# Early routing of the first expert: a separate top-2 test, running count and gather for expert 0 ahead of the full MoE routing

A Trainium2 kernel in raw Bass, reviewed for correctness before it was run.

## The reference

~~~python
import math
import jax, jax.numpy as jnp
from jax import lax
import numpy as np
D_MODEL = 1024
BATCH = 1
SEQ = 256
DEPTH = 2
EPS = 1e-6
RET_HEADS = 4
RET_DK = 128
RET_DV = 128
RET_CHUNK = 128
ROPE_BASE = 10000.0
DA_PATTERNS = ((128, 1), (512, 4), (2048, 16))
DA_HEADS_PER_GROUP = 4
DA_HEADS = DA_HEADS_PER_GROUP * len(DA_PATTERNS)
DA_DH = 64
ML_HEADS = 4
ML_DK = 64
ML_DV = 128
ML_CHUNK = 128
ML_CONV = 4
D_FF = 2816
N_EXPERTS = 8
TOP_K = 2
D_FF_EXPERT = 3584
SPLIT_SIZES = (RET_HEADS * RET_DK, RET_HEADS * RET_DK, RET_HEADS * RET_DV, RET_HEADS * RET_DV,
               DA_HEADS * DA_DH, DA_HEADS * DA_DH, DA_HEADS * DA_DH,
               ML_HEADS * ML_DK, ML_HEADS * ML_DK, ML_HEADS * ML_DV, ML_HEADS * ML_DV, ML_HEADS, ML_HEADS,
               D_MODEL, D_MODEL, D_MODEL)
P_IN = sum(SPLIT_SIZES)
kernel_name = 'hybrid_gated_retention_dilattn_mlstm_moe'
def rms_norm(x, w):
    xf = x.astype(jnp.float32)
    y = xf * lax.rsqrt(jnp.mean(xf * xf, axis=-1, keepdims=True) + EPS)
    return (y * w.astype(jnp.float32)).astype(x.dtype)
def head_rms(x, w):
    xf = x.astype(jnp.float32)
    return xf * lax.rsqrt(jnp.mean(xf * xf, axis=-1, keepdims=True) + EPS) * w.astype(jnp.float32)
def rotary(x, pos):
    half = x.shape[-1] // 2
    inv = jnp.power(ROPE_BASE, -jnp.arange(half, dtype=jnp.float32) / half)
    ang = pos.astype(jnp.float32)[:, None] * inv[None, :]
    cos = jnp.cos(ang)[None, :, None, :]
    sin = jnp.sin(ang)[None, :, None, :]
    xf = x.astype(jnp.float32)
    x1, x2 = xf[..., :half], xf[..., half:]
    return jnp.concatenate([x1 * cos - x2 * sin, x1 * sin + x2 * cos], axis=-1)
def to_chunks(t, c):
    b, s = t.shape[:2]
    t = t.reshape((b, s // c, c) + t.shape[2:])
    return jnp.swapaxes(jnp.swapaxes(t, 0, 1), 2, 3)
def from_chunks(t):
    t = jnp.swapaxes(jnp.swapaxes(t, 2, 3), 0, 1)
    b, n, c = t.shape[:3]
    return t.reshape((b, n * c) + t.shape[3:])
def retention(q, k, v):
    B, S, H, DK = q.shape
    DV = v.shape[-1]
    C = RET_CHUNK
    q = q.astype(jnp.float32)
    k = k.astype(jnp.float32) * (DK ** -0.5)
    v = v.astype(jnp.float32)
    log_gamma = jnp.log1p(-jnp.exp2(-5.0 - jnp.arange(H, dtype=jnp.float32)))
    idx = jnp.arange(C, dtype=jnp.float32)
    rel = idx[:, None] - idx[None, :]
    intra = jnp.where(rel >= 0, jnp.exp(log_gamma[:, None, None] * jnp.maximum(rel, 0.0)), 0.0)
    q_dec = jnp.exp(log_gamma[:, None] * (idx + 1.0))[None, :, :, None]
    k_dec = jnp.exp(log_gamma[:, None] * (C - 1.0 - idx))[None, :, :, None]
    c_dec = jnp.exp(log_gamma * C)[None, :, None, None]
    def step(state, blk):
        qb, kb, vb = blk
        scores = jnp.einsum('bhik,bhjk->bhij', qb, kb) * intra
        out = (jnp.einsum('bhij,bhjv->bhiv', scores, vb)
               + jnp.einsum('bhik,bhkv->bhiv', qb, state) * q_dec)
        state = state * c_dec + jnp.einsum('bhjk,bhjv->bhkv', kb * k_dec, vb)
        return state, out
    state0 = jnp.zeros((B, H, DK, DV), jnp.float32)
    _, out = lax.scan(step, state0, (to_chunks(q, C), to_chunks(k, C), to_chunks(v, C)))
    return from_chunks(out)
def dilated_group(q, k, v, window, dilation):
    B, S, Hg, Dh = q.shape
    M = window // dilation
    L = -(-S // dilation)
    L = -(-L // M) * M
    nb = L // M
    S_pad = L * dilation
    def to_sub(t):
        t = jnp.pad(t, ((0, 0), (0, S_pad - S), (0, 0), (0, 0)))
        t = t.reshape(B, L, dilation, Hg, Dh).transpose(0, 2, 3, 1, 4)
        return t.reshape(B, dilation, Hg, nb, M, Dh)
    def with_prev(t):
        prev = jnp.pad(t[:, :, :, :-1], ((0, 0), (0, 0), (0, 0), (1, 0), (0, 0), (0, 0)))
        return jnp.concatenate([prev, t], axis=4)
    qs = to_sub(q)
    kk = with_prev(to_sub(k))
    vv = with_prev(to_sub(v))
    s = jnp.einsum('brhnqd,brhnkd->brhnqk', qs, kk) * (Dh ** -0.5)
    qi = jnp.arange(M)[:, None]
    kj = jnp.arange(2 * M)[None, :]
    dist = qi + M - kj
    band = (dist >= 0) & (dist <= M)
    first = (jnp.arange(nb)[:, None, None] == 0) & (kj[None] < M)
    valid = band[None] & jnp.logical_not(first)
    s = jnp.where(valid, s, -jnp.inf)
    m = jnp.max(s, axis=-1, keepdims=True)
    p = jnp.exp(s - m)
    l = jnp.sum(p, axis=-1, keepdims=True)
    o = jnp.einsum('brhnqk,brhnkd->brhnqd', p, vv) / l
    lse = (m + jnp.log(l))[..., 0]
    o = o.reshape(B, dilation, Hg, L, Dh).transpose(0, 3, 1, 2, 4).reshape(B, S_pad, Hg, Dh)[:, :S]
    lse = lse.reshape(B, dilation, Hg, L).transpose(0, 3, 1, 2).reshape(B, S_pad, Hg)[:, :S]
    return o, lse
def dilated_attention(q, k, v):
    outs, lses = [], []
    for g, (window, dilation) in enumerate(DA_PATTERNS):
        sl = slice(g * DA_HEADS_PER_GROUP, (g + 1) * DA_HEADS_PER_GROUP)
        o, lse = dilated_group(q[:, :, sl], k[:, :, sl], v[:, :, sl], window, dilation)
        outs.append(o)
        lses.append(lse)
    outs = jnp.stack(outs, axis=0)
    w = jax.nn.softmax(jnp.stack(lses, axis=0), axis=0)
    return jnp.sum(w[..., None] * outs, axis=0)
def causal_dwconv(x, w):
    K, ch = w.shape
    return lax.conv_general_dilated(x, w[:, None, :].astype(x.dtype), window_strides=(1,),
                                    padding=((K - 1, 0),), dimension_numbers=('NWC', 'WIO', 'NWC'),
                                    feature_group_count=ch)
def mlstm(q, k, v, i_pre, f_pre):
    B, S, H, DK = q.shape
    DV = v.shape[-1]
    C = ML_CHUNK
    q = q.astype(jnp.float32)
    k = k.astype(jnp.float32) * (DK ** -0.5)
    v = v.astype(jnp.float32)
    ig = i_pre.astype(jnp.float32)
    logf = jax.nn.log_sigmoid(f_pre.astype(jnp.float32))
    causal = jnp.tril(jnp.ones((C, C), dtype=bool))
    def step(carry, blk):
        Cm, nm, mm = carry
        qb, kb, vb, ib, fb = blk
        b = jnp.cumsum(fb, axis=-1)
        D = jnp.where(causal, b[..., :, None] - b[..., None, :] + ib[..., None, :], -jnp.inf)
        inter = b + mm[..., None]
        m = jnp.maximum(inter, jnp.max(D, axis=-1))
        Dw = jnp.exp(D - m[..., None])
        wi = jnp.exp(inter - m)
        s = jnp.einsum('bhid,bhjd->bhij', qb, kb) * Dw
        num = jnp.einsum('bhij,bhjv->bhiv', s, vb) + wi[..., None] * jnp.einsum('bhid,bhdv->bhiv', qb, Cm)
        den = jnp.sum(s, axis=-1) + wi * jnp.einsum('bhid,bhd->bhi', qb, nm)
        h = num / jnp.maximum(jnp.abs(den), jnp.exp(-m))[..., None]
        m_new = m[..., -1]
        wk = jnp.exp(b[..., -1:] - b + ib - m_new[..., None])
        wc = jnp.exp(b[..., -1] + mm - m_new)
        Cm = wc[..., None, None] * Cm + jnp.einsum('bhj,bhjd,bhjv->bhdv', wk, kb, vb)
        nm = wc[..., None] * nm + jnp.einsum('bhj,bhjd->bhd', wk, kb)
        return (Cm, nm, m_new), h
    carry0 = (jnp.zeros((B, H, DK, DV), jnp.float32), jnp.zeros((B, H, DK), jnp.float32),
              jnp.zeros((B, H), jnp.float32))
    _, out = lax.scan(step, carry0, (to_chunks(q, C), to_chunks(k, C), to_chunks(v, C),
                                     to_chunks(ig, C), to_chunks(logf, C)))
    return from_chunks(out)
def hybrid_mixer(h, w_in, ret_norm_w, da_q_norm_w, da_k_norm_w, ml_conv_w, ml_i_bias, ml_f_bias,
                 ml_norm_w, w_br_ret, w_br_da, w_br_ml, w_out, pos):
    B, S, _ = h.shape
    dt = h.dtype
    z = h @ w_in
    offsets = np.cumsum(np.array(SPLIT_SIZES))[:-1].tolist()
    (rq, rk, rv, rg, dq, dk, dv, mq, mk, mv, mo, mi, mf, g_ret, g_da, g_ml) = jnp.split(z, offsets, axis=-1)
    r_out = retention(rotary(rq.reshape(B, S, RET_HEADS, RET_DK), pos),
                      rotary(rk.reshape(B, S, RET_HEADS, RET_DK), pos),
                      rv.reshape(B, S, RET_HEADS, RET_DV))
    r_out = head_rms(r_out, ret_norm_w.reshape(RET_HEADS, RET_DV)).reshape(B, S, RET_HEADS * RET_DV)
    o_ret = (r_out * jax.nn.silu(rg.astype(jnp.float32))).astype(dt)
    qa = head_rms(dq.reshape(B, S, DA_HEADS, DA_DH), da_q_norm_w)
    ka = head_rms(dk.reshape(B, S, DA_HEADS, DA_DH), da_k_norm_w)
    va = dv.reshape(B, S, DA_HEADS, DA_DH).astype(jnp.float32)
    o_da = dilated_attention(qa, ka, va).reshape(B, S, DA_HEADS_PER_GROUP * DA_DH).astype(dt)
    qk = jax.nn.silu(causal_dwconv(jnp.concatenate([mq, mk], axis=-1), ml_conv_w))
    mq_c, mk_c = jnp.split(qk, 2, axis=-1)
    m_out = mlstm(mq_c.reshape(B, S, ML_HEADS, ML_DK), mk_c.reshape(B, S, ML_HEADS, ML_DK),
                  mv.reshape(B, S, ML_HEADS, ML_DV), mi + ml_i_bias, mf + ml_f_bias)
    m_out = head_rms(m_out, ml_norm_w.reshape(ML_HEADS, ML_DV)).reshape(B, S, ML_HEADS * ML_DV)
    o_ml = (m_out * jax.nn.sigmoid(mo.astype(jnp.float32))).astype(dt)
    y = (jax.nn.sigmoid(g_ret) * (o_ret @ w_br_ret)
         + jax.nn.sigmoid(g_da) * (o_da @ w_br_da)
         + jax.nn.sigmoid(g_ml) * (o_ml @ w_br_ml))
    return y @ w_out
def swiglu(h, w_gate, w_up, w_down):
    return (jax.nn.silu(h @ w_gate) * (h @ w_up)) @ w_down
def moe_swiglu(h, w_router, b_router, w_gate, w_up, w_down):
    B, S, D = h.shape
    ht = h.reshape(B * S, D)
    logits = (ht @ w_router).astype(jnp.float32) + b_router.astype(jnp.float32)
    top_v, top_i = lax.top_k(logits, TOP_K)
    probs = jax.nn.softmax(top_v, axis=-1)
    gates = jnp.sum(jax.nn.one_hot(top_i, N_EXPERTS, dtype=jnp.float32) * probs[..., None], axis=1)
    out = jnp.zeros((B * S, D), jnp.float32)
    for e in range(N_EXPERTS):
        a = jax.nn.silu(ht @ w_gate[e]) * (ht @ w_up[e])
        out = out + gates[:, e:e + 1] * (a @ w_down[e]).astype(jnp.float32)
    return out.astype(h.dtype).reshape(B, S, D)
def setup_inputs(seed: int = 0) -> dict:
    key = jax.random.key(seed)
    ks = jax.random.split(key, 24)
    f32 = jnp.float32
    def nrm(k, shape, scale):
        return jax.random.normal(k, shape, f32) * scale
    n_dense = (DEPTH + 1) // 2
    n_moe = DEPTH // 2
    ret_w = RET_HEADS * RET_DV
    da_out = DA_HEADS_PER_GROUP * DA_DH
    ml_w = ML_HEADS * ML_DV
    return {
        'x': nrm(ks[0], (BATCH, SEQ, D_MODEL), 1.0),
        'norm1_w': 1.0 + nrm(ks[1], (DEPTH, D_MODEL), 0.05),
        'w_in': nrm(ks[2], (DEPTH, D_MODEL, P_IN), D_MODEL ** -0.5),
        'ret_norm_w': 1.0 + nrm(ks[3], (DEPTH, ret_w), 0.05),
        'da_q_norm_w': 1.0 + nrm(ks[4], (DEPTH, DA_DH), 0.05),
        'da_k_norm_w': 1.0 + nrm(ks[5], (DEPTH, DA_DH), 0.05),
        'ml_conv_w': nrm(ks[6], (DEPTH, ML_CONV, 2 * ML_HEADS * ML_DK), ML_CONV ** -0.5),
        'ml_i_bias': nrm(ks[7], (DEPTH, ML_HEADS), 0.1),
        'ml_f_bias': jnp.linspace(3.0, 6.0, ML_HEADS, dtype=f32)[None, :] + nrm(ks[8], (DEPTH, ML_HEADS), 0.1),
        'ml_norm_w': 1.0 + nrm(ks[9], (DEPTH, ml_w), 0.05),
        'w_br_ret': nrm(ks[10], (DEPTH, ret_w, D_MODEL), ret_w ** -0.5),
        'w_br_da': nrm(ks[11], (DEPTH, da_out, D_MODEL), da_out ** -0.5),
        'w_br_ml': nrm(ks[12], (DEPTH, ml_w, D_MODEL), ml_w ** -0.5),
        'w_out': nrm(ks[13], (DEPTH, D_MODEL, D_MODEL), D_MODEL ** -0.5),
        'norm2_w': 1.0 + nrm(ks[14], (DEPTH, D_MODEL), 0.05),
        'ffn_w_gate': nrm(ks[15], (n_dense, D_MODEL, D_FF), D_MODEL ** -0.5),
        'ffn_w_up': nrm(ks[16], (n_dense, D_MODEL, D_FF), D_MODEL ** -0.5),
        'ffn_w_down': nrm(ks[17], (n_dense, D_FF, D_MODEL), D_FF ** -0.5),
        'moe_w_router': nrm(ks[18], (n_moe, D_MODEL, N_EXPERTS), D_MODEL ** -0.5),
        'moe_b_router': nrm(ks[19], (n_moe, N_EXPERTS), 0.01),
        'moe_w_gate': nrm(ks[20], (n_moe, N_EXPERTS, D_MODEL, D_FF_EXPERT), D_MODEL ** -0.5),
        'moe_w_up': nrm(ks[21], (n_moe, N_EXPERTS, D_MODEL, D_FF_EXPERT), D_MODEL ** -0.5),
        'moe_w_down': nrm(ks[22], (n_moe, N_EXPERTS, D_FF_EXPERT, D_MODEL), D_FF_EXPERT ** -0.5),
    }
def reference(x, norm1_w, w_in, ret_norm_w, da_q_norm_w, da_k_norm_w, ml_conv_w, ml_i_bias, ml_f_bias,
              ml_norm_w, w_br_ret, w_br_da, w_br_ml, w_out, norm2_w, ffn_w_gate, ffn_w_up, ffn_w_down,
              moe_w_router, moe_b_router, moe_w_gate, moe_w_up, moe_w_down):
    pos = jnp.arange(x.shape[1], dtype=jnp.int32)
    for layer in range(DEPTH):
        h = rms_norm(x, norm1_w[layer])
        x = x + hybrid_mixer(h, w_in[layer], ret_norm_w[layer], da_q_norm_w[layer], da_k_norm_w[layer],
                             ml_conv_w[layer], ml_i_bias[layer], ml_f_bias[layer], ml_norm_w[layer],
                             w_br_ret[layer], w_br_da[layer], w_br_ml[layer], w_out[layer], pos)
        h = rms_norm(x, norm2_w[layer])
        j = layer // 2
        if layer % 2 == 0:
            x = x + swiglu(h, ffn_w_gate[j], ffn_w_up[j], ffn_w_down[j])
        else:
            x = x + moe_swiglu(h, moe_w_router[j], moe_b_router[j], moe_w_gate[j], moe_w_up[j], moe_w_down[j])
    return x
_drawn_inputs = setup_inputs
def setup_inputs(seed=0):
    import zlib
    import numpy as np
    out = dict(_drawn_inputs(seed))
    spreads = {}
    factors = {'da_q_norm_w': 7.983, 'da_k_norm_w': 4.295, 'ml_i_bias': 64.0, 'moe_b_router': 3.716}
    for name, (base, spread) in spreads.items():
        noise = np.random.default_rng([zlib.crc32(name.encode()), seed]).standard_normal(out[name].shape)
        drawn = base * np.exp(spread * noise) if base else spread * noise
        out[name] = __import__('jax').numpy.asarray(drawn.astype(out[name].dtype))
    for name, factor in factors.items():
        out[name] = (out[name] * factor).astype(out[name].dtype)
    return out
~~~

## The kernel before

This version passed the check below.

Parts that the change does not touch are left out, as marked.

~~~python
from contextlib import ExitStack
import math
import numpy as np
import concourse.bass as bass
from concourse import mybir
F32 = mybir.dt.float32
F32R = mybir.dt.float32r
I32 = mybir.dt.int32
ALU = mybir.AluOpType
ACT = mybir.ActivationFunctionType
AX = mybir.AxisListType.X
P = 128
D = 1024
KD = D // P
S = 256
TT = S // P
DEPTH = 2
EPS = 1e-6
RH, RDV = 4, 128
GROUPS = ((128, 1), (512, 4), (2048, 16))
NG = len(GROUPS)
GH, DH = 4, 64
NH = NG * GH
MH, MDK, MDV = 4, 64, 128
TAPS = 4
FF = 2816
NE, FE = 8, 3584
C = 512
SLOT = 4 * C
KH = KD // 2
BLK = 3 * P
GATES = 2 * MH
IN_DV_END = 2048 + 3 * NH * DH
IN_QK = IN_DV_END
IN_MV = IN_QK + 2 * MH * MDK
IN_GATES = IN_MV + 2 * MH * MDV
IN_G = IN_GATES + 2 * MH
P_IN = IN_G + 3 * D
Z_RV, Z_RG, Z_DQ = 1024, 1536, 2048
Z_DK = Z_DQ + NH * DH
Z_DV = Z_DK + NH * DH
Z_MV = IN_DV_END
Z_MO = Z_MV + MH * (MDV + 1)
Z_G = Z_MO + MH * MDV
ZW = Z_G + 3 * D
RING_B, RING_L = 6, 3
ROUND = 6
N_LOOP = 8
N_G = 6
S_TAIL = 2 + 2 * (N_LOOP + 3 + N_G)
A_HEAD = 4 + 2 * (N_LOOP + 3 + 2)
A_TAIL = (0, 4, 5, 1, 0, 4, 5, 1, 0)
A_SLOTS = 2 + 2 * N_LOOP + 6 + 2 * N_G + 2 + 1 + 2 + 4
F_CHUNKS = FF // C
F_SLOTS = 6 * (F_CHUNKS + 1)
F_TILES = TT * (F_CHUNKS + 1)
F_SUMS = 2 * TT * F_CHUNKS
ROT_STEPS = 4
EXTRA = 5
ITEMS = NE + EXTRA
FEW = 3
ORDER_OF = (3, 0, 4, 1, 5, 6)
FEW_IDS = (0, 2, 4)
HC = P // 2
QC = P // 4
CAP = 3 * QC
E_SLOTS = 46
PLACES = 20
S_G, S_U, S_D = (0, 16), (8, 28), (24, 36, 40)
E_WIDE = (4 * C, FE - 4 * C)
LAST_PLACE = (7 * E_SLOTS) % PLACES
# ... lines 72 to 80 left out
RAW_A = _raw_places()
MIXER_USES = [max(seen for p, seen, _ in RAW_A.values() if p == place) for place in range(2)]
CONST = {}
SMALL = {}
# ... lines 85 to 90 left out
N_CONST = _place(CONST, [("ident", P), ("rot", 2 * TT * 64), ("decay", RH * BLK), ("damask", NG * BLK),
                         ("mlmask", BLK), ("tri", P), ("ones", P), ("iota", P), ("sel", MH * P)])
N_SMALL = _place(SMALL, [("norm1", DEPTH * KD), ("norm2", DEPTH * KD), ("retn", DEPTH * 4), ("mln", DEPTH * 4),
                         ("qn", DEPTH), ("kn", DEPTH), ("conv", DEPTH * 4 * TAPS), ("ib", DEPTH), ("fb", DEPTH),
                         ("rb", NE), ("gates", DEPTH * KD * 8), ("router", KD * NE)])
def build(nc, a):
    with ExitStack() as ctx:
        home = {}
        def sb(name, shape, dt=F32):
            home[name] = (nc.sbuf_base + 31) // 32 * 32
            return ctx.enter_context(nc.sbuf_tensor("sb_" + name, shape, dt))
        def over(place, name, shape, dt, at=0):
            return nc.alloc_sbuf_tensor_at("sb_" + name, shape, dt, offset=home[place] + at)
        def sem(name):
            return ctx.enter_context(nc.semaphore(name))
# ... lines 106 to 125 left out
        ps = ctx.enter_context(nc.psum_tensor("ps", [P, 8, 512], F32))
        ml_rows = nc.dram_tensor("ml_rows_dram", [MH, S], F32).ap()
# ... lines 128 to 141 left out
        zf = z[:, :, :].rearrange("p t n -> p (t n)")
        ident, tri, ones, iota = con("ident"), con("tri"), con("ones"), con("iota")
        rot = con("rot").rearrange("p (t f d) -> p t f d", t=TT, f=2)
        decay = con("decay").rearrange("p (h n) -> p h n", h=RH)
        damask = con("damask").rearrange("p (g n) -> p g n", g=NG)
        mlmask = con("mlmask")
        def stat(at, n):
            return st[:, at:at + n]
        ss2, rstd2 = stat(0, 2), stat(2, 2)
        ccol = stat(20, 8).rearrange("p (t h) -> p t h", t=TT)
        emcol = stat(28, 8)
        rss, rrs = stat(36, 8), stat(44, 8)
        mss, mrs, mden = stat(52, 8), stat(60, 8), stat(68, 8)
        dss = stat(76, 48).rearrange("p (t n) -> p t n", t=TT)
        drs = stat(124, 48).rearrange("p (t n) -> p t n", t=TT)
        dneg = stat(172, 24).rearrange("p (g t h) -> p g t h", g=NG, t=TT)
        dl = stat(196, 24).rearrange("p (g t h) -> p g t h", g=NG, t=TT)
        dco = stat(220, 24).rearrange("p (g t h) -> p g t h", g=NG, t=TT)
        dtmp = stat(244, 8)
        lg = stat(252, 16).rearrange("p (t n) -> p t n", t=TT)
        m1 = stat(268, 16).rearrange("p (t n) -> p t n", t=TT)
        m2 = stat(284, 16).rearrange("p (t n) -> p t n", t=TT)
        rt = stat(300, 16).rearrange("p (t n) -> p t n", t=TT)
        v12 = stat(316, 8).rearrange("p (t n) -> p t n", t=TT)
        posx = stat(324, 16).rearrange("p (t n) -> p t n", t=TT)
        slotg = stat(360, 2 * TT).rearrange("p (c t) -> p c t", c=2)
        cnt, rank = stat(372, 8), stat(388, 8)
        eidf = stat(396, 16)
        selx = stat(412, 8)
        rtmp = stat(420, 16).rearrange("p (t n) -> p t n", t=TT)
        ssh = stat(436, 2 * TT).rearrange("p (h t) -> p h t", h=2)
        blk2 = w2[:, :].rearrange("p (h n) -> p h n", h=4)
        blkz = z[:, :, 0:2 * BLK].rearrange("p t (h n) -> p t h n", h=2)
# ... lines 175 to 180 left out
        row_parts = [rows[:, 0, :], rows[:, 1, :]] + [w4a[0:MH, c, TAPS - 1:] for c in range(4)]
        gate_cols = stat(252, TT * GATES).rearrange("p (t g) -> p t g", t=TT)
        ringb = zf[:, 0:RING_B * SLOT].rearrange("p (r n) -> p r n", r=RING_B)
        spare = zf[:, RING_B * SLOT:]
        y_sb = z[:, :, Z_G:Z_G + D]
        act_sb = spare[:, 0:TT * C].rearrange("p (t n) -> p t n", t=TT)
        sil_sb = spare[:, TT * C:2 * TT * C].rearrange("p (t n) -> p t n", t=TT)
        at_decay = CONST["decay"][0]
        at_rank = CONST["mlmask"][0]
        def ranked(at, n):
            return const[:, at_rank + at:at_rank + at + n]
        places_of = ranked(0, 3 * NE)
        room, runs, key = ranked(24, NE), ranked(32, NE), ranked(40, NE)
        fewer = ranked(48, (NE - 1) * (NE - 1)).rearrange("p (a b) -> p a b", b=NE - 1)
        order_all = ranked(100, NE)
        order = order_all[:, 1:]
        sums = ranked(108, 3 * 2 * NE).rearrange("p (s n) -> p s n", n=2 * NE)
        late_of, third, two = ranked(160, NE), ranked(168, NE), ranked(176, NE)
        found = const[:, at_decay + SLOT:at_decay + SLOT + ITEMS * 3 * NE].rearrange("p (i n) -> p i n", n=3 * NE)
        ysb = const[:, at_decay + SLOT:at_decay + SLOT + D].rearrange("p (b n) -> p b n", b=2)
        at_rot = CONST["rot"][0]
        pick = const[:, at_rot:at_rot + TT * CAP].rearrange("p (t n) -> p t n", t=TT)
        known = const[:, at_rot + TT * CAP:at_rot + TT * CAP + len(ORDER_OF) * NE].rearrange("p (i n) -> p i n", n=NE)
        order_of = stat(440, len(ORDER_OF))
        weighted_pick = con("sel").rearrange("p (t c n) -> p t c n", t=TT, c=2)
        second_pick = z[:, :, Z_DQ:Z_DQ + S].rearrange("p t (c n) -> p t c n", c=2)
        half_z = [z[:, t, c:c + SLOT] for c in (Z_DQ + S, Z_G + 2 * C, Z_MV, 0) for t in range(TT)]
        out_lanes = [(1 * (A_SLOTS + F_SLOTS) + S_TAIL + 6 + n) % RING_L for n in range(3)]
        place = [const[:, at_decay:at_decay + SLOT], *half_z[0:2], raw_heads[:, :], *half_z[2:], ringa1[:, :], ringa0[:, :],
                 *(w[:, k, :] for k in out_lanes for w in (raw_whi, raw_wlo)), raw_hlo[:, :], raw_hhi[:, :]]
        ml_value = z[:, :, Z_MV:Z_MO].rearrange("p t (h n) -> p t h n", n=MDV + 1)
        ml_sum = ps[:, 4:8, 0:2 * (MDV + 1)].rearrange("p b (c n) -> p b c n", n=MDV + 1)
        router = router_w[:, :].rearrange("p (k c e) -> p k c e", c=2, e=NE)
        logit_rows, fold = w4a[0:2 * NE, 0, 0:S], stat(340, NE)[0:2 * NE]
        raw_a = [sem(f"raw_a{i}") for i in range(6)]
        raw_b = [sem(f"raw_b{i}") for i in range(RING_B)]
        raw_e = [*(sem(f"raw_e{i}") for i in range(PLACES - RING_B - 4)), *raw_b, *raw_a[2:]]
        hi_done = sem("hi_done")
        split = sem("split")
        narrow_hi, narrow_lo = sem("narrow_hi"), sem("narrow_lo")
        total_in, mean_ok, root_ok, half_ok = sem("total_in"), sem("mean_ok"), sem("root_ok"), sem("half_ok")
        used = sem("used")
        ident_in, consts_in, x_in, out_done = sem("ident_in"), sem("consts_in"), sem("x_in"), sem("out_done")
# ... lines 224 to 238 left out
        rqk_t, rqk_sb, rsc_mm, rsc_sb, rpv_mm, rpv_sq, ro_out = (
            sem(n) for n in ("rqk_t", "rqk_sb", "rsc_mm", "rsc_sb", "rpv_mm", "rpv_sq", "ro_out"))
        dsq, dsum, dn_ok = sem("dsq"), sem("dsum"), sem("dn_ok")
        dqk_t, dqk_sb, dsc_mm, dsc_sb, dexp, dp_t, dp_sb, dpv_mm, dpv_sb = (
            sem(n) for n in ("dqk_t", "dqk_sb", "dsc_mm", "dsc_sb", "dexp", "dp_t", "dp_sb", "dpv_mm", "dpv_sb"))
        dln, dlse, dwt, do_out = sem("dln"), sem("dlse"), sem("dwt"), sem("do_out")
        ml_stored, spread_in, mdw_in, mdw, msc_mm, msc_sb, mpv_mm, mh_sb, msq, mo_out = (
            sem(n) for n in ("ml_stored", "spread_in", "mdw_in", "mdw", "msc_mm", "msc_sb", "mpv_mm", "mh_sb", "msq", "mo_out"))
        ot_t, ot_hi, ot_lo, br_half, br_out = (sem(n) for n in ("ot_t", "ot_hi", "ot_lo", "br_half", "br_out"))
        sig_ok, x_end = sem("sig_ok"), sem("x_end")
        silu, a_ok, a_t, a_hi, a_lo, d_out = (sem(n) for n in ("silu", "a_ok", "a_t", "a_hi", "a_lo", "d_out"))
        router_mm, logit_sb, x_quarter, gather_pair = (
            sem(n) for n in ("router_mm", "logit_sb", "x_quarter", "gather_pair"))
        lg_mm, lg_e, lg_d, sel_ok, cnt_mm, rank_ok, route_ok = (
            sem(n) for n in ("lg_mm", "lg_e", "lg_d", "sel_ok", "cnt_mm", "rank_ok", "route_ok"))
        pick_ok, gather_mm, gt_hi, gt_lo, y_ok = (
            sem(n) for n in ("pick_ok", "gather_mm", "gt_hi", "gt_lo", "y_ok"))
        slots_ok = sem("slots_ok")
        scat_mm, row_sum, pool_chain, last_ok = sem("scat_mm"), sem("row_sum"), sem("pool_chain"), sem("last_ok")
        pick_step, pick_turned, pick_copied = (sem(n) for n in ("pick_step", "pick_turned", "pick_copied"))
        eaten = sem("eaten")
        e_silu, e_mult, e_turned, first_copied, last_copied = (
            sem(n) for n in ("e_silu", "e_mult", "e_turned", "first_copied", "last_copied"))
        def first_item(j):
            return isinstance(j, int) and j == 0
        def gathered(j, k):
            if first_item(j):
                return ps[:, 4 + k // 2, k % 2 * HC:(k % 2 + 1) * HC]
            return ps[:, k // KH, k % KH * P:(k % KH + 1) * P]
        def number(layer, phase, s, r=0):
            at = layer * (A_SLOTS + F_SLOTS) + (A_SLOTS if phase == "B" else 0) + s
            return r * ROUND + at
        def ordinal(layer, s):
            return layer * F_SLOTS + s
        def lane(layer, phase, s):
            return number(layer, phase, s) % RING_L
        head = Z_G + 2 * C
# ... lines 276 to 333 left out
        def landed_last(last, s):
# ... lines 335 to 337 left out
            return raw_e[(LAST_PLACE + s) % PLACES], (last - 6) * (each * 16) + (before + s // PLACES + 1) * 16
        def slot_of(j, s, final=False):
            return place[(LAST_PLACE + s) % PLACES if final else place_at(j, s)]
        def signal_of(j, s, final=False):
            return landed_last(j, s) if final else landed(j, s)
        def rows_in(s):
# ... lines 344 to 367 left out
        Q_HALF, Q_MV, Q_MO, Q_G = N_LOOP, N_LOOP + 1, N_LOOP + 2, N_LOOP + 3
        N_Q = Q_G + N_G
        S_BR = S_TAIL
        ORDER = (0, 1, N_LOOP, 4, 5, 6, 3, 2, 7)
        Q_THIN = ORDER.index(N_LOOP)
# ... lines 373 to 385 left out
        HALF = FF - F_CHUNKS * C
# ... lines 387 to 394 left out
        def _(sp):
# ... lines 396 to 411 left out
            for layer in range(DEPTH):
# ... lines 413 to 440 left out
                wd = a["moe_w_down"][0].rearrange("e f d -> (e f) d")
                def into(j, s, e, final=False):
                    dst = slot_of(j, s, final)[:, 0:wide_of(s)].rearrange("p (k n) -> p k n", k=rows_in(s))
                    sp.dma_start(dst, expert_slot(gu, wd, e, s)).then_inc(signal_of(j, s, final)[0], 16)
# ... lines 445 to 661 left out
        def _(pe):
            def mm3(out, lh, ll, rh, rl, start, stop):
                nc.tensor.matmul(out, lh, rh, start=start, stop=False)
                nc.tensor.matmul(out, ll, rh, start=False, stop=False)
                return nc.tensor.matmul(out, lh, rl, start=False, stop=stop)
            def mm(out, l, r, start=True, stop=True):
                return nc.tensor.matmul(out, l, r, start=start, stop=stop)
            def turn(out, src):
# ... lines 670 to 693 left out
            def warm(n):
                for _ in range(n):
                    mm(ps[:, 0, 0:P], ident, ident)
            def fill(n):
                slot = hhi[:, row(2, 0), :]
                for _ in range(n):
# ... lines 700 to 711 left out
            for layer in range(DEPTH):
                L = layer + 1
# ... lines 714 to 797 left out
                def ret_scores():
                    pe.wait_ge(rqk_sb, L)
                    for h in range(RH):
                        mm(ps[:, 4 + h, 0:S], qk[:, RH + h, 0:P], qk[:, h, :])
                        m = mm(ps[:, 4 + h, S:BLK], qk[:, RH + h, P:S], qk[:, h, P:S])
                    m.then_inc(rsc_mm, 1)
                def weighted(bank0, src, vcol, width, m_of=None):
                    for h in range(4):
                        o = slice(h * width, (h + 1) * width)
                        v = [z[:, t, vcol + h * width:vcol + (h + 1) * width] for t in range(TT)]
                        mm(ps[:, bank0, o], src(h)[:, 0:P], v[0])
                        mm(ps[:, bank0 + 1, o], src(h)[:, P:S], v[0], stop=False)
                        m = mm(ps[:, bank0 + 1, o], src(h)[:, S:BLK], v[1], start=False)
                    return m
                def ret_out():
# ... lines 813 to 826 left out
                def da_scores(g):
# ... lines 828 to 832 left out
                    for h in range(GH):
                        r = slice(h % 2 * DH, (h % 2 + 1) * DH)
                        q, k = qk[r, h // 2, :], qk[r, 2 + h // 2, :]
                        mm(ps[:, 4 + h, 0:P], q[:, 0:P], k[:, 0:P])
                        m = mm(ps[:, 4 + h, P:BLK], q[:, P:S], k)
                    m.then_inc(dsc_mm, 1)
                def da_turn_p(g):
# ... lines 840 to 848 left out
                def ml_scores():
                    pe.wait_ge(conv_act, L)
                    pe.wait_ge(dpv_sb, L * NG)
                    for h in range(MH):
                        r = slice(h % 2 * MDK, (h % 2 + 1) * MDK)
                        q, k = w4b[r, h // 2, :], w4b[r, 2 + h // 2, :]
                        mm(ps[:, 4 + h, 0:S], k[:, 0:P], q)
                        m = mm(ps[:, 4 + h, S:BLK], k[:, P:S], q[:, P:S])
                    m.then_inc(msc_mm, 1)
                def ml_out():
                    pe.wait_ge(msc_sb, L)
                    s = lambda h: blkm[:, h // 2, h % 2, :]
                    for h in range(MH):
                        o = [ml_sum[:, 2 * t + h // 2, h % 2, :] for t in range(TT)]
                        v = [ml_value[:, t, h, :] for t in range(TT)]
                        mm(o[0], s(h)[:, 0:P], v[0])
                        mm(o[1], s(h)[:, P:S], v[0], stop=False)
                        m = mm(o[1], s(h)[:, S:BLK], v[1], start=False)
                    m.then_inc(mpv_mm, 1)
                def turn_out(n, bank, col):
# ... lines 869 to 940 left out
                if layer == 0:
# ... lines 942 to 945 left out
                    def f_up(s, i, r=0, n=C):
                        pe.wait_ge(a_ok, i * 2)
                        for h in range(2):
                            product(0, "B", s + h, r, (2, 3), (hhi, hlo), row(2, KH * h), h == 0, h == 1, n)
                    def f_turn(i, n=4, first=False):
                        pe.wait_ge(a_ok, i * 2 + 2)
                        if not first:
# ... lines 953 to 975 left out
                    f_first(1, 0, 0, True)
                    f_first(2, 0, 1, False, ready=10)
                    f_first(3, 2, 1, False)
                    f_gate(4, 1)
                    f_turn(0, first=True)
# ... lines 981 to 998 left out
                    for t in range(TT):
                        m = f_last(s + 5, t, 0, (hhi, hlo), KD - kl, kl, False)
                    m.then_inc(used, 1)
                    for t in range(TT):
# ... lines 1003 to 1006 left out
                    for t in range(TT):
                        m = f_last(s + 7, t, 1, (hhi, hlo), KD - kl, kl, False)
                    m.then_inc(used, 1)
                    continue
                pe.wait_ge(narrow_lo, 1)
                for h in range(2):
                    if h == 0:
                        pe.wait_ge(ht_lo, 4 * (3 * layer + 2) + 2)
                    else:
                        turn_rest()
                        fill(14)
                    for k in range(KH * h, KH * h + KH):
                        if h == 1 and k % 2 == 0:
                            if k > KH:
                                fill(2)
                            pe.wait_ge(ht_lo, 4 * (3 * layer + 2) + k // 2 + 1)
                        for v in (hhi, hlo):
                            m = mm(ps[0:2 * NE, 2, 0:S], router[:, k].rearrange("p c e -> p (c e)"), v[:, row(2, k), :],
                                   start=k == 0 and v is hhi, stop=k == KD - 1 and v is hlo)
                m.then_inc(router_mm, 1)
                fill(4)
                pe.wait_ge(logit_sb, 1)
                for t in range(TT):
                    m = mm(ps[:, 3, t * NE:(t + 1) * NE], logit_rows[:, t * P:(t + 1) * P], fold)
                m.then_inc(lg_mm, 1)
                fill(19)
                pe.wait_ge(sel_ok, 1)
                mm(ps[:, 1, 0:2 * NE], tri, rt.rearrange("p t n -> p (t n)"), stop=False)
                mm(ps[:, 1, NE:2 * NE], ones, rt[:, 0, :], start=False).then_inc(cnt_mm, 1)
                mm(ps[:, 3, 0:NE], ones, rt[:, 0, :], stop=False)
                mm(ps[:, 3, 0:NE], ones, rt[:, 1, :], start=False).then_inc(cnt_mm, 1)
                fill(5)
                def e_product(j, s0, step, bank, n_groups, final, after=None):
                    n = E_WIDE[step] // 4
                    for k in range(KD):
                        if first_item(j) and s0 == 0 and k % 2 == 0:
                            pe.wait_ge((gt_hi, gt_lo)[k // KH], k % KH // 2 + 1)
                        pe.wait_ge(*signal_of(j, s0 + k, final))
                        w = slot_of(j, s0 + k, final)
                        for g in range(n_groups):
                            for c in range(4):
                                m = mm(ps[c * QC:(c + 1) * QC, bank + g, 0:n], tok_x[:, k, g * QC:(g + 1) * QC],
                                       w[:, c * n:(c + 1) * n], k == 0, k == KD - 1)
                        m.then_inc(eaten, 1)
                        if after is not None:
                            after(k)
                def e_turn(j, step, n_groups):
                    pe.wait_ge(e_mult, j * 2 + (step + 1))
                    for g in range(n_groups):
                        for b in range(KH - step):
# ... lines 1057 to 1059 left out
                def e_down(j, s, n_groups, final):
                    pe.wait_ge(*signal_of(j, s, final))
                    w = slot_of(j, s, final).rearrange("p (k n) -> p k n", k=2)
                    for kk in range(2):
# ... lines 1064 to 1071 left out
                        for h in range(2):
                            for g in range(2):
                                at = h * HC + g * QC
                                m = mm(ps[at:at + QC, 6, :], act_t[:, g, b, tokens], w[:, kk, h * C:(h + 1) * C],
                                       first, last)
                        if n_groups > 2:
                            if kk == 0:
                                held = b, tokens
                            else:
                                for h in range(2):
                                    for part, (b_, tokens_) in enumerate((held, (b, tokens))):
                                        at = h * HC + part * QC
                                        m = mm(ps[at:at + QC, 7, :], act_t[:, 2, b_, tokens_],
                                               w[:, part, h * C:(h + 1) * C], s == S_D[0], s == E_SLOTS - 1)
                    m.then_inc(eaten, 1)
# ... lines 1087 to 1089 left out
                def scatter(j, t, sets, banks):
                    for h in range(2):
                        rows_h = slice(h * HC, (h + 1) * HC)
                        for c in range(sets):
                            m = mm(ps[:, banks[h], :], pick_t[rows_h, c, t * P:(t + 1) * P], ysb[rows_h, c, :],
                                   c == 0, c == sets - 1)
                    return m
# ... lines 1097 to 1106 left out
                def gather(j, n):
                    if first_item(j):
                        pe.wait_ge(pick_ok, 1)
                    else:
                        pe.wait_ge(pick_step, (j - 1) * 5 + 5)
                    for k in range(KD):
                        for t in range(TT):
                            m = mm(gathered(j, k)[:, 0:n], w1t[:, t, k * P:(k + 1) * P], pick[:, t, 0:n],
                                   start=t == 0, stop=t == 1)
                        if first_item(j):
# ... lines 1117 to 1122 left out
                def turn_picks(j, sets):
# ... lines 1124 to 1127 left out
                    m.then_inc(pick_turned, 1)
                def item(j, n_groups, sets_before, next_rows, final=False):
                    if not first_item(j):
                        pe.wait_ge(gt_hi, j * 2 + 2)
# ... lines 1132 to 1144 left out
                    copied_back(j, 0)
                    if not first_item(j):
                        pe.wait_ge(y_ok, j)
                    for s in range(S_D[0], S_U[1]):
                        e_down(j, s, n_groups, final)
                    e_product(j, S_U[1], 1, 3, n_groups, final)
                    for s in range(S_D[1], S_D[2]):
                        e_down(j, s, n_groups, final)
                    e_turn(j, 1, n_groups)
                    if not final:
                        gather(j + 1, next_rows)
                    copied_back(j, 1)
                    for s in range(S_D[2], E_SLOTS):
                        e_down(j, s, n_groups, final)
                        if s == S_D[2] + 1:
                            turn_picks(j, n_groups - 1)
                pe.wait_ge(tok_ok, TT)
                gather(0, HC)
                item(0, 2, 0, CAP)
                item(1, 3, 1, HC)
                item(2, 2, 2, CAP)
                item(3, 3, 1, HC)
                item(4, 2, 2, CAP)
                item(5, 3, 1, CAP)
                pe.wait_ge(last_ok, 1)
                last = pe.value_load(eid[0:1, 14:15], min_val=1, max_val=EXTRA + 1) + (NE - 2)
                with pe.Fori(NE - 2, last) as j:
                    item(j, 3, 2, CAP)
                item(last, 2, 2, HC, final=True)
                pe.wait_ge(y_ok, last + 1)
                pe.wait_ge(pick_copied, last + 1)
                for t in range(TT):
                    scatter(last, t, 1, (2 + 2 * t, 3 + 2 * t)).then_inc(scat_mm, 1)
        @block.scalar
        def _(act):
            def turned_hi(n, done, dcount, scale, banks):
                for b in banks:
# ... lines 1182 to 1191 left out
            for layer in range(DEPTH):
                L = layer + 1
# ... lines 1194 to 1219 left out
                act.wait_ge(row_exp, L)
                nc.scalar.activation(row_parts[3], row_parts[2], ACT.Ln, bias=ones[0:MH, 0:1]).then_inc(row_ln, 1)
                for s in range(s_rows, 2 + 2 * N_LOOP):
                    hi_of(act, layer, "A", s)
# ... lines 1224 to 1436 left out
        def _(dve):
            V = nc.vector
# ... lines 1439 to 1471 left out
            for layer in range(DEPTH):
                L = layer + 1
# ... lines 1474 to 1513 left out
                V.tensor_tensor(w4a[:, :, TAPS - 1:], ps[:, 0:4, 0:S],
                                rrow.unsqueeze(1).to_broadcast([P, 4, S]), ALU.mult).then_inc(conv_pad, 1)
                lo_a(4)
                dve.wait_ge(conv_pad, L)
# ... lines 1518 to 1530 left out
                R = lambda n: row_parts[n]
# ... lines 1532 to 1624 left out
                dve.wait_ge(rpv_sq, L)
                V.tensor_reduce(rss, big2.rearrange("p t (h d) -> p (t h) d", d=RDV), AX, ALU.add).then_inc(total_in, 1)
                lo_a(3 + 2 * Q_MO)
                wait_root(1)
# ... lines 1629 to 1636 left out
                def da_masked(g):
                    dve.wait_ge(dsc_mm, layer * NG + g + 1)
                    for h in (slice(0, 2), slice(2, 4)):
# ... lines 1640 to 1643 left out
                        V.tensor_reduce(dneg[:, g, 0, h], blk2[:, h, 0:P], AX, ALU.max)
                        link(V.tensor_reduce(dneg[:, g, 1, h], blk2[:, h, P:BLK], AX, ALU.max))
                        V.tensor_scalar(dneg[:, g, :, h], dneg[:, g, :, h], -1.0, None, ALU.mult).then_inc(dsc_sb, 1)
                def da_keep(g):
# ... lines 1648 to 1674 left out
                for a_ in range(2):
                    m = V.tensor_tensor(blkm[:, a_], blkm[:, a_], mlmask.unsqueeze(1).to_broadcast([P, 2, BLK]), ALU.add)
                m.then_inc(mdw_in, 1)
                lo_a(3 + 2 * (Q_G + 4))
                dve.wait_ge(dln, L)
                G = lambda v, g: v[:, g, :, :].rearrange("p t h -> p (t h)")
                over = dtmp.unsqueeze(1).to_broadcast([P, NG, 8])
                flat = lambda v: v.rearrange("p g t h -> p g (t h)")
                link(V.tensor_tensor(flat(dco), flat(dco), flat(dneg), ALU.subtract))
# ... lines 1684 to 1717 left out
                dve.wait_ge(msq, L)
                V.tensor_reduce(mss, w1[:, 0:TT * 512].rearrange("p (n d) -> p n d", d=MDV), AX, ALU.add).then_inc(total_in, 1)
                wait_root(2)
                big2h = big2.rearrange("p t (h d) -> p (t h) d", d=MDV)
# ... lines 1722 to 1788 left out
                def route_constants():
                    V.memset(posx[:, :, :], -1000.0)
                    link(V.memset(eidf, 0.0))
                    V.memset(sums[:, :, :], 0.0)
                    V.memset(places_of[:, 0:1], 0.0)
                    V.memset(order_all[:, 0:1], -1.0)
                    V.memset(room[:, 0:1], float(HC))
                x_add(0)
                if layer == 0:
# ... lines 1798 to 1808 left out
                if layer == 0:
# ... lines 1810 to 1845 left out
                    dve.wait_ge(rstd_ok, 2)
                    f_round(4, 1, before=False)
                    with dve.Fori(0, F_CHUNKS - 2) as i:
                        f_round(10, i + 2, i)
# ... lines 1850 to 1865 left out
                    total()
                    continue
                dve.wait_ge(rstd_ok, 2 * DEPTH)
                V.tensor_scalar(w1t[:, 0, :], x[:, 0, :], rstd2[:, 0:1], None, ALU.mult).then_inc(tok_ok, 1)
                dve.wait_ge(router_mm, 1)
                V.tensor_copy(logit_rows, ps[0:2 * NE, 2, 0:S]).then_inc(logit_sb, 1)
                dve.wait_ge(lg_mm, 1)
                for t in range(TT):
                    m = V.scalar_tensor_tensor(out=lg[:, t, :], in0=ps[:, 3, t * NE:(t + 1) * NE], scalar=rstd2[:, t:t + 1],
                                               in1=par("rb", 0, NE), op0=ALU.mult, op1=ALU.add)
                link(m)
                def first_max(src, v, m, cum):
                    link(V.tensor_reduce(v, src, AX, ALU.max))
                    link(V.tensor_tensor(m, src, v.to_broadcast([P, TT, NE]), ALU.is_equal))
                    for t in range(TT):
                        c = V.tensor_tensor_scan(cum[:, t, :], ones[:, 0:NE], m[:, t, :], 0.0, ALU.mult, ALU.add)
                    link(c)
                    link(V.scalar_tensor_tensor(out=m, in0=cum, scalar=1.0, in1=m, op0=ALU.is_equal, op1=ALU.mult))
                first_max(lg, v12[:, :, 0:1], m1, rt)
                link(V.scalar_tensor_tensor(out=rtmp, in0=m1, scalar=-1e30, in1=lg, op0=ALU.mult, op1=ALU.add))
                first_max(rtmp, v12[:, :, 1:2], m2, rt)
                V.tensor_tensor(v12[:, :, 2:3], v12[:, :, 1:2], v12[:, :, 0:1], ALU.subtract).then_inc(lg_d, 1)
                V.tensor_tensor(rt, m1, m2, ALU.add).then_inc(sel_ok, 1)
                dve.wait_ge(lg_e, 1)
                link(V.tensor_scalar(v12[:, :, 3:4], v12[:, :, 2:3], 1.0, None, ALU.add))
                link(V.reciprocal(v12[:, :, 3:4], v12[:, :, 3:4]))
                link(V.tensor_tensor(v12[:, :, 2:3], v12[:, :, 2:3], v12[:, :, 3:4], ALU.mult))
                dve.wait_ge(cnt_mm, 1)
                dve.wait_ge(sel_ok, 1)
                link(V.scalar_tensor_tensor(out=posx[:, :, 0:NE], in0=ps[:, 1, 0:16].rearrange("p (t n) -> p t n", t=TT),
                                            scalar=1000.0, in1=rt, op0=ALU.add, op1=ALU.mult))
                link(V.tensor_scalar(posx[:, :, 0:NE], posx[:, :, 0:NE], 1000.0, None, ALU.subtract))
                for t in range(TT):
                    m = V.tensor_scalar(pick[:, t, 0:HC], iota[:, 0:HC], posx[:, t, 0:1], None, ALU.is_equal)
                m.then_inc(pick_ok, 1)
                dve.wait_ge(cnt_mm, 2)
                link(V.tensor_copy(cnt, ps[:, 3, 0:NE]))
                link(V.scalar_tensor_tensor(out=key, in0=cnt, scalar=float(NE), in1=iota[:, 0:NE], op0=ALU.mult,
                                            op1=ALU.add))
                others = [P, NE - 1, NE - 1]
                link(V.tensor_tensor(fewer, key[:, 1:].unsqueeze(1).to_broadcast(others),
                                     key[:, 1:].unsqueeze(2).to_broadcast(others), ALU.is_lt))
                V.tensor_reduce(order, fewer, AX, ALU.add).then_inc(rank_ok, 1)
                def tokens(j, rows_n):
                    if not first_item(j):
                        dve.wait_ge(gather_mm, j * 2 + 2)
                    for k in range(KH, KD):
                        if first_item(j) and k == KH:
                            dve.wait_ge(gather_pair, 3)
                        elif first_item(j) and k == KH + 2:
                            dve.wait_ge(gather_mm, 2)
                        m = V.tensor_scalar(tok_x[:, k, 0:rows_n], gathered(j, k)[:, 0:rows_n], par("norm2", KD + k),
                                            None, ALU.mult)
# ... lines 1919 to 1935 left out
                def pick_places(j, sets, next_rows):
                    at = slotg
                    for t in range(TT):
                        for c in range(sets):
                            here = iota[:, HC:CAP].unsqueeze(1).to_broadcast([P, 4, QC]) if c else \
                                iota[:, 0:HC].unsqueeze(1).to_broadcast([P, 2, HC])
                            for out, choice in ((weighted_pick, 0), (second_pick, 1)):
                                m = V.tensor_scalar(out[:, t, c, :].rearrange("p (r n) -> p r n", r=4 if c else 2), here,
                                                    at[:, choice, t:t + 1], v12[:, t, 3 - choice:4 - choice],
                                                    ALU.is_equal, ALU.mult)
                    m.then_inc(pick_step, 1)
                    dve.wait_ge(pick_step, j * 5 + 1)
# ... lines 1948 to 1953 left out
                    for t in range(TT):
                        m = V.tensor_scalar(pick[:, t, 0:next_rows], iota[:, 0:next_rows], at[:, 0, t:t + 1], None,
                                            ALU.is_equal)
                    m.then_inc(pick_step, 1)
                    dve.wait_ge(pick_step, j * 5 + 4)
                    for t in range(TT):
                        m = V.scalar_tensor_tensor(out=pick[:, t, 0:next_rows], in0=iota[:, 0:next_rows],
                                                   scalar=at[:, 1, t:t + 1], in1=pick[:, t, 0:next_rows],
                                                   op0=ALU.is_equal, op1=ALU.add)
                    m.then_inc(pick_step, 1)
                def copy_picks(j, sets):
# ... lines 1965 to 1967 left out
                def item(j, n_groups, next_rows):
# ... lines 1969 to 1979 left out
                    copy_picks(j, n_groups - 1)
                tokens(0, HC)
                item(0, 2, CAP)
                item(1, 3, HC)
                item(2, 2, CAP)
                item(3, 3, HC)
                item(4, 2, CAP)
                item(5, 3, CAP)
# ... lines 1988 to 1996 left out
def _constants():
# ... lines 1998 to 2017 left out
    put("mlmask", np.concatenate([ml[:P, :], ml[P:, P:]], 1))
    put("tri", np.triu(np.ones((P, P), f), 1))
    put("ones", np.ones((P, P), f))
    put("iota", np.broadcast_to(np.arange(P, dtype=f), (P, P)))
    put("sel", np.repeat(np.eye(MH, dtype=f), P, 1))
    return c
# ... lines 2024 to 2040 left out
_WHOLE = ["x", "w_in", "w_br_ret", "w_br_da", "w_br_ml", "w_out", "ffn_w_gate", "ffn_w_up", "ffn_w_down",
          "moe_w_gate", "moe_w_up", "moe_w_down"]
def kernel(**inputs):
# ... lines 2044 to 2047 left out
    arrays["const"], arrays["small"] = _constants(), _small(w)
    nc = bacc.Bacc("TRN2", target_bir_lowering=False, num_devices=1)
    a = {name: nc.dram_tensor(f"in_{name}_dram", v.shape, mybir.dt.from_np(v.dtype), kind="ExternalInput").ap()
         for name, v in arrays.items()}
    a["out"] = nc.dram_tensor("out_dram", w["x"].shape, F32, kind="ExternalOutput").ap()
# ... lines 2053 to 2056 left out
~~~

## The change

The MoE layer's first gather only needs the tokens routed to expert 0, so it should not wait for the whole top-2 selection. The change counts, per token, how many logits exceed expert 0's, marks tokens where fewer than two do, and turns the marks into slot numbers with a small triangular matmul. From those it builds the first `pick` matrix. The tensor engine can then gather item 0 while the vector engine finishes the second maximum and the softmax weights; the full count matmuls move behind that gather, into PSUM bank 2.

~~~diff
--- before.py
+++ after.py
@@ -201,8 +201,9 @@
         at_rot = CONST["rot"][0]
         pick = const[:, at_rot:at_rot + TT * CAP].rearrange("p (t n) -> p t n", t=TT)
         known = const[:, at_rot + TT * CAP:at_rot + TT * CAP + len(ORDER_OF) * NE].rearrange("p (i n) -> p i n", n=NE)
         order_of = stat(440, len(ORDER_OF))
+        above, in_first = stat(228, TT), stat(230, TT)
         weighted_pick = con("sel").rearrange("p (t c n) -> p t c n", t=TT, c=2)
         second_pick = z[:, :, Z_DQ:Z_DQ + S].rearrange("p t (c n) -> p t c n", c=2)
         half_z = [z[:, t, c:c + SLOT] for c in (Z_DQ + S, Z_G + 2 * C, Z_MV, 0) for t in range(TT)]
         out_lanes = [(1 * (A_SLOTS + F_SLOTS) + S_TAIL + 6 + n) % RING_L for n in range(3)]
@@ -253,8 +254,9 @@
             sem(n) for n in ("lg_mm", "lg_e", "lg_d", "sel_ok", "cnt_mm", "rank_ok", "route_ok"))
         pick_ok, gather_mm, gt_hi, gt_lo, y_ok = (
             sem(n) for n in ("pick_ok", "gather_mm", "gt_hi", "gt_lo", "y_ok"))
         slots_ok = sem("slots_ok")
+        first_ok, first_mm = sem("first_ok"), sem("first_mm")
         scat_mm, row_sum, pool_chain, last_ok = sem("scat_mm"), sem("row_sum"), sem("pool_chain"), sem("last_ok")
         pick_step, pick_turned, pick_copied = (sem(n) for n in ("pick_step", "pick_turned", "pick_copied"))
         eaten = sem("eaten")
         e_silu, e_mult, e_turned, first_copied, last_copied = (
@@ -1028,15 +1030,13 @@
                 pe.wait_ge(logit_sb, 1)
                 for t in range(TT):
                     m = mm(ps[:, 3, t * NE:(t + 1) * NE], logit_rows[:, t * P:(t + 1) * P], fold)
                 m.then_inc(lg_mm, 1)
-                fill(19)
-                pe.wait_ge(sel_ok, 1)
-                mm(ps[:, 1, 0:2 * NE], tri, rt.rearrange("p t n -> p (t n)"), stop=False)
-                mm(ps[:, 1, NE:2 * NE], ones, rt[:, 0, :], start=False).then_inc(cnt_mm, 1)
-                mm(ps[:, 3, 0:NE], ones, rt[:, 0, :], stop=False)
-                mm(ps[:, 3, 0:NE], ones, rt[:, 1, :], start=False).then_inc(cnt_mm, 1)
-                fill(5)
+                fill(7)
+                pe.wait_ge(first_ok, 1)
+                mm(ps[:, 2, 0:TT], tri, in_first, stop=False)
+                mm(ps[:, 2, 1:TT], ones, in_first[:, 0:1], start=False).then_inc(first_mm, 1)
+                fill(6)
                 def e_product(j, s0, step, bank, n_groups, final, after=None):
                     n = E_WIDE[step] // 4
                     for k in range(KD):
                         if first_item(j) and s0 == 0 and k % 2 == 0:
@@ -1159,8 +1159,13 @@
                         if s == S_D[2] + 1:
                             turn_picks(j, n_groups - 1)
                 pe.wait_ge(tok_ok, TT)
                 gather(0, HC)
+                pe.wait_ge(sel_ok, 1)
+                mm(ps[:, 2, 0:2 * NE], tri, rt.rearrange("p t n -> p (t n)"), stop=False)
+                mm(ps[:, 2, NE:2 * NE], ones, rt[:, 0, :], start=False).then_inc(cnt_mm, 1)
+                mm(ps[:, 3, 0:NE], ones, rt[:, 0, :], stop=False)
+                mm(ps[:, 3, 0:NE], ones, rt[:, 1, :], start=False).then_inc(cnt_mm, 1)
                 item(0, 2, 0, CAP)
                 item(1, 3, 1, HC)
                 item(2, 2, 2, CAP)
                 item(3, 3, 1, HC)
@@ -1880,9 +1885,20 @@
                     for t in range(TT):
                         c = V.tensor_tensor_scan(cum[:, t, :], ones[:, 0:NE], m[:, t, :], 0.0, ALU.mult, ALU.add)
                     link(c)
                     link(V.scalar_tensor_tensor(out=m, in0=cum, scalar=1.0, in1=m, op0=ALU.is_equal, op1=ALU.mult))
+                link(V.tensor_tensor(posx, lg, lg[:, :, 0:1].to_broadcast([P, TT, NE]), ALU.is_gt))
+                link(V.tensor_reduce(above, posx, AX, ALU.add))
+                V.tensor_scalar(in_first, above, 1.5, None, ALU.is_lt).then_inc(first_ok, 1)
                 first_max(lg, v12[:, :, 0:1], m1, rt)
+                dve.wait_ge(first_mm, 1)
+                dve.wait_ge(first_ok, 1)
+                link(V.scalar_tensor_tensor(out=above, in0=ps[:, 2, 0:TT], scalar=1000.0, in1=in_first, op0=ALU.add,
+                                            op1=ALU.mult))
+                link(V.tensor_scalar(above, above, 1000.0, None, ALU.subtract))
+                for t in range(TT):
+                    m = V.tensor_scalar(pick[:, t, 0:HC], iota[:, 0:HC], above[:, t:t + 1], None, ALU.is_equal)
+                m.then_inc(pick_ok, 1)
                 link(V.scalar_tensor_tensor(out=rtmp, in0=m1, scalar=-1e30, in1=lg, op0=ALU.mult, op1=ALU.add))
                 first_max(rtmp, v12[:, :, 1:2], m2, rt)
                 V.tensor_tensor(v12[:, :, 2:3], v12[:, :, 1:2], v12[:, :, 0:1], ALU.subtract).then_inc(lg_d, 1)
                 V.tensor_tensor(rt, m1, m2, ALU.add).then_inc(sel_ok, 1)
@@ -1891,14 +1907,11 @@
                 link(V.reciprocal(v12[:, :, 3:4], v12[:, :, 3:4]))
                 link(V.tensor_tensor(v12[:, :, 2:3], v12[:, :, 2:3], v12[:, :, 3:4], ALU.mult))
                 dve.wait_ge(cnt_mm, 1)
                 dve.wait_ge(sel_ok, 1)
-                link(V.scalar_tensor_tensor(out=posx[:, :, 0:NE], in0=ps[:, 1, 0:16].rearrange("p (t n) -> p t n", t=TT),
+                link(V.scalar_tensor_tensor(out=posx[:, :, 0:NE], in0=ps[:, 2, 0:16].rearrange("p (t n) -> p t n", t=TT),
                                             scalar=1000.0, in1=rt, op0=ALU.add, op1=ALU.mult))
                 link(V.tensor_scalar(posx[:, :, 0:NE], posx[:, :, 0:NE], 1000.0, None, ALU.subtract))
-                for t in range(TT):
-                    m = V.tensor_scalar(pick[:, t, 0:HC], iota[:, 0:HC], posx[:, t, 0:1], None, ALU.is_equal)
-                m.then_inc(pick_ok, 1)
                 dve.wait_ge(cnt_mm, 2)
                 link(V.tensor_copy(cnt, ps[:, 3, 0:NE]))
                 link(V.scalar_tensor_tensor(out=key, in0=cnt, scalar=float(NE), in1=iota[:, 0:NE], op0=ALU.mult,
                                             op1=ALU.add))
~~~

## The check

The check is the build for the chip, then a run in the instruction-level simulator with its race detector on. The run must end, and the outputs must be finite and agree with the reference within bounds. The ways it can end:

A. it passes
B. a data race: two accesses to the same memory (SBUF, PSUM or DRAM) that nothing orders, a PSUM bank conflict among them
C. a semaphore race: a wait that different increments can meet, or an increment or clear that is not ordered with a wait and can change what the wait sees
D. deadlock or hang: instructions wait on each other for ever, whether the build finds the cycle, the simulator stops, or the run times out
E. NaN or inf turns up in an output or on the way
F. wrong values: finite, but they differ from the reference by more than the check allows
G. a read of memory that was never written or still holds another tile's data, or an access out of bounds
H. the build refuses the kernel: no space, an operand or instruction that the hardware rules do not allow, or a check of the builder such as low-precision accumulation
I. the chip stops the program with an error

## The review, before the run

**Semaphores and progress.** `first_ok` and `first_mm` are each incremented once, in layer 1 only, because layer 0 leaves by `continue`.
- DVE raises `first_ok` before it waits on `first_mm`. PE waits on `first_ok`, then raises `first_mm` on the second matmul.
- PE then needs `tok_ok` and `pick_ok`. DVE raises `pick_ok` straight after `first_mm`.
- PE's later `pe.wait_ge(sel_ok, 1)` is met by DVE with no new wait in between.
- DVE's `lg_e` wait depends on ACT. In the old order `pick_ok` came after `lg_e`, so ACT must already do that exp before it waits for the gather.
- `cnt_mm` still reaches 2, and DVE waits for 1 and then 2. No cycle was found.

**PSUM bank 2.** It is used three times.
- Router logits are read by `V.tensor_copy(logit_rows, ...)`, and PE waits on `logit_sb` before going further.
- The expert-0 count is read by DVE after `first_mm`. PE rewrites the bank only after `sel_ok`, which follows that linked read in DVE order.
- The full count is read after `cnt_mm` 1. Item 0 has `n_groups` 2, so its gate products from bank 0 fill banks 0 and 1. Bank 1 would no longer be a safe home for the counts; bank 2 is.
- `fill` cannot target bank 2: it already ran inside the router's accumulation there and during DVE's read of it.

**PSUM bank 3.** The logits are consumed into `lg` before `sel_ok`, so the count matmuls are ordered behind them. `V.tensor_copy(cnt, ...)` precedes `tokens(0, HC)`. The k ≥ 4 gate steps wait on `gt_lo` before the up product at bank 3 can start. This is safe.

**Accumulation bits.** `tri` with `in_first` starts a group on columns 0:2 over all 128 partitions. `ones` with `start=False` then adds tile 0's total to column 1 only. This is the old 16-column pattern at width 2. The PSUM page of the Trainium skill says a starting matmul clears the bank's bits, and no other group is open there. The one-column fp32 matmul is legal by everything shown.

**Same-engine ordering on DVE.**
- `posx` as scratch, and `above` after the reduction, both go through `link`.
- `in_first` is covered by `dve.wait_ge(first_ok, 1)` before the `scalar_tensor_tensor` reads it. That wait also covers the overwrite of `above`.
- `posx` is fully rewritten later, since its last dimension is 8 = `NE`, so losing the -1000 memset does not matter.

**Storage.** `above` and `in_first` occupy columns 228 to 231, inside `dco` (220 to 243). `dco` belongs to dilated attention, whose results feed the layer-1 residual that the router input depends on. Its readers are therefore ordered before. `lg` (252 on), `v12` and the other routing columns shown do not overlap.

**Values.** `triu(…, 1)` gives the exclusive prefix. `(pos + 1000) * in_first - 1000` is exact for counts up to 256 and gives -1000 for unselected tokens. A strict `is_gt` gives index 0 the win on ties, matching `first_max` and `top_k`. `in_first` therefore equals `rt[:, :, 0]`, and `pick` equals the old one.

**Earlier gather.** Banks 4 to 7 are free, because the router matmuls already waited for the last `ht_lo`. PE still issues its last `fill`, which reads `hhi`, before the gather signals. Moving `cnt_mm` later only delays DVE, since `pick_ok` is now raised before DVE's `cnt_mm` waits.

**Least trusted place.** `pick_ok` used to imply that `posx` and the softmax weights were final, and now it does not. A consumer in the omitted GpSimd or ScalarE code that relied on it would race. The only visible waiter is the first `gather`, which reads just `pick` and `w1t`. Users of the ranks have the later `rank_ok`, still raised after `posx`.

A 86%, B 4%, C 1%, D 2%, E 0.5%, F 2%, G 1.5%, H 2.5%, I 0.5%.

Forecast: A

## The result

The version passed the check. It also gave the right result on a Trainium2 chip.

## Which parts matter

Each of these was run through the same check:

- the change without its part at lines 1032 to 1038 (from `fill(19)`) of the kernel before: deadlocked ("DeadlockException: Deadlock detected! / simulate(): machine quiescent with 55 timeline(s) still parked — deadlock: /   core 0 I-11851: parked on SemWait { wait: SyncWait { sync_type: semaphore, id: 223, ant_name: Some("lg_d"), wait_mode: sem_ge_imm, wait_value: Some(1), wait_reg: None }, receive_overhead_ns: 8 }")
- the change without its part at lines 1163 to 1163 (from `item(0, 2, 0, CAP)`) of the kernel before: deadlocked ("DeadlockException: Deadlock detected! / simulate(): machine quiescent with 25 timeline(s) still parked — deadlock: /   core 0 I-11841: parked on SemWait { wait: SyncWait { sync_type: semaphore, id: 243, ant_name: Some("eaten"), wait_mode: sem_ge_imm, wait_value: Some(8), wait_reg: None }, receive_overhead_ns: 8 }")
- the change without its part at lines 1884 to 1885 (from `first_max(lg, v12[:, :, 0:1], m1, rt)`) of the kernel before: deadlocked ("DeadlockException: Deadlock detected! / simulate(): machine quiescent with 49 timeline(s) still parked — deadlock: /   core 0 I-11840: parked on SemWait { wait: SyncWait { sync_type: semaphore, id: 220, ant_name: Some("gather_pair"), wait_mode: sem_ge_imm, wait_value: Some(1), wait_reg: None }, receive_overhead_ns: 8 }")

## Why

The change splits one handshake between the tensor and vector engines into two, and each new semaphore has its producer ahead of anything its consumer could be holding.

**The early handshake.**
- In code order, DVE raises `first_ok` on the `in_first` instruction, runs `first_max(lg, ...)`, and only then reaches `dve.wait_ge(first_mm, 1)`. PE reaches `pe.wait_ge(first_ok, 1)` and then raises `first_mm`.
- Without the PE part, PE keeps its old `pe.wait_ge(sel_ok, 1)` and never raises `first_mm`. DVE's `first_mm` wait stands before both `lg_d` and `sel_ok`. DVE therefore waits on PE and PE waits on DVE. The run printed a waiter parked on `lg_d`.
- Without the DVE part, `first_ok` is never raised, and PE waits for it before `gather(0, HC)`. The printed waiter on `gather_pair` fits a gather that never starts.

**The later count.**
- PE waits on `sel_ok` and raises `cnt_mm` twice, after the gather and before `item(0, 2, 0, CAP)`. DVE's `cnt_mm` waits come before `rank_ok` and `tokens(0, HC)`.
- Without the moved matmuls, DVE stops at `dve.wait_ge(cnt_mm, 1)`. The run printed a waiter on `eaten` for 8, which fits item 0 starving without the second half of its tokens. The lines that raise `gt_hi` and `gt_lo` are left out.

**PSUM bank 2.**
- `logit_sb` orders DVE's copy of the router logits before the small count.
- `first_mm` orders that count before DVE's read. The read is a `link`ed instruction ahead of `sel_ok`, so PE's full count overwrites the bank only afterwards.
- `cnt_mm` orders the full count before its read, and item 0 with two groups writes `bank + g`, which is banks 0 and 1 if its gate product starts at bank 0.
- Keeping the full count in bank 1 is the small slip to fear. Formerly `pick_ok` came after the read of the counts in bank 1, so PE could not start item 0 before that read. Now it comes before, and if item 0's gate product starts at bank 0, PE could write bank 1 while DVE still reads it. Not run.

**Accumulation.** The first small matmul starts both columns. The second adds tile 0's total to column 1 with `start=False`. On the chip, with `start` left at its default, column 1 would lose its own prefix and tokens of tile 1 would get wrong slots. Not run.

**Same-engine reads.** `dve.wait_ge(first_ok, 1)` covers DVE's own read of `in_first` and its overwrite of `above`. The VectorE page of the Trainium skill says engine order alone does not make a same-engine read after write safe; its measurement is of two consecutive instructions, whereas here `first_max` stands between, and `first_mm` already follows `first_ok` through PE. Removing this wait was not run.

**Values.**
- Expert 0 has the lowest index, so it wins every tie, and "fewer than two logits strictly greater" is exactly membership in the top two.
- The same test for another expert would need ties with lower indices counted as losses.
- `(pos + 1000) * in_first - 1000` is exact for these small integers, and -1000 never matches `iota`.

**Storage.** `above` and `in_first` (columns 228 to 231) lie inside `dco` (220 to 243). Its visible use is in dilated attention, which precedes the router. `posx` serves as scratch and is fully rewritten later, since 16 columns over two tiles are 8 = `NE` each.

The three runs show that these parts need one another. They do not test the bank choice, the tie rule or the individual waits; those rest on the full pass, the chip run and the code.

## On a chip

The version also gave the right result on a Trainium2 chip, so the values held there at least in that run. One run does not cover every timing: the PSUM page of the Trainium skill says the chip does not arbitrate bank collisions, so the bank 2 order rests on `logit_sb`, `first_mm`, `sel_ok` and `cnt_mm` in the code.

## The review in hindsight

The forecast was right. The step that decided it was placing both sides of the new handshake in code order: "DVE raises `first_ok` before it waits on `first_mm`. PE waits on `first_ok`, then raises `first_mm` on the second matmul." Two of the three runs with a part left out break this handshake and deadlock, each with a printed waiter that fits it; the third breaks the later count.

Two inferences from the passing version also carried weight. The old code raised `pick_ok` after the `lg_e` wait, so ACT's exp could not depend on the gather. `fill` already ran inside the router's accumulation in bank 2, which speaks against `fill` writing that bank; the router's output covers only partitions 0 to 15 there and the target line of `fill` is left out, so for the other partitions the new counts rest on the pass.

The review also saw a reason for the counts to leave bank 1: "Bank 1 would no longer be a safe home for the counts; bank 2 is." Its least trusted place, a reader of `pick_ok` in lines left out, was a fair reservation; the pass with the race detector on showed no such race. Its "`fill` cannot target bank 2" was stated more firmly than the printed lines allow.

## What to carry to other kernels

When a signal is moved earlier, list everything it used to imply, not just the data it names: here `pick_ok` also implied that the counts in bank 1 had been read, and the change moved those counts to bank 2. When one handshake becomes two, place every raise and wait on both engines in code order; leaving out any one of the three parts tested here deadlocked the run. A shortcut for one index should be checked against the tie rule of the general path.
